# A change to a kernel

A Trainium2 kernel in raw Bass. Each change is traced through the code before it is run; then its result is given, and at the end why.

## The inputs

From the reference program:

~~~python
D_MODEL = 1024
BATCH = 1
SEQ = 128
DEPTH = 1
DEC_BATCH = 1
DEC_SEQ = 128
PAST_LEN = 128
GRID_W = 64
N_HEADS_ATT = 8
N_KV_HEADS = 2
GQA_GROUP = N_HEADS_ATT // N_KV_HEADS
DH_ATT = 64
D_ATT = N_HEADS_ATT * DH_ATT
ROPE_THETA = 10000.0
Q_BLOCK = 128
N_HEADS_M = 4
DH_M = 128
D_M = N_HEADS_M * DH_M
CHUNK = 128
D_MIX = D_ATT + D_M
N_GATE_COLS = 4 * N_HEADS_M
P_IN = D_ATT + 2 * N_KV_HEADS * DH_ATT + 4 * D_M + N_GATE_COLS
N_EXPERTS = 64
TOP_K = 8
N_GROUPS = 8
TOPK_GROUPS = 4
D_EXPERT = 256
ROUTED_SCALE = 2.5
TOKEN_BLOCK = 128
EPS = 1e-6
NEG_INIT = -1e30
kernel_name = "hybrid_mlstm_gqa_moe_diffusion_step"
_drawn_inputs = setup_inputs
def setup_inputs(seed: int = 0) -> dict:
    key = jax.random.key(seed)
    ks = jax.random.split(key, 32)
    nrm = lambda i, shape, s=1.0: jax.random.normal(ks[i], shape, jnp.float32) * s
    d = D_MODEL
    return {
        "x_prompt": nrm(0, (BATCH, SEQ, d)),
        "x_sample": nrm(1, (DEC_BATCH, DEC_SEQ, d)),
        "cache_attn_k": nrm(2, (DEC_BATCH, DEPTH, N_KV_HEADS, PAST_LEN, DH_ATT)),
        "cache_attn_v": nrm(3, (DEC_BATCH, DEPTH, N_KV_HEADS, PAST_LEN, DH_ATT)),
        "state_mlstm_c": nrm(4, (DEC_BATCH, DEPTH, 2, N_HEADS_M, DH_M, DH_M), 0.1),
        "state_mlstm_n": nrm(5, (DEC_BATCH, DEPTH, 2, N_HEADS_M, DH_M), 0.1),
        "state_mlstm_m": nrm(6, (DEC_BATCH, DEPTH, 2, N_HEADS_M), 0.5),
        "c": nrm(7, (DEC_BATCH, d)),
        "c_ctx": nrm(8, (d,)),
        "w_mod": nrm(9, (DEPTH, d, 6 * d), 0.3 * d ** -0.5),
        "b_mod": nrm(10, (DEPTH, 6 * d), 0.02),
        "norm1_w": 1.0 + nrm(11, (DEPTH, d), 0.05),
        "norm2_w": 1.0 + nrm(12, (DEPTH, d), 0.05),
        "w_in": nrm(13, (DEPTH, d, P_IN), d ** -0.5),
        "q_norm_w": 1.0 + nrm(14, (DEPTH, DH_ATT), 0.05),
        "k_norm_w": 1.0 + nrm(15, (DEPTH, DH_ATT), 0.05),
        "b_gates": nrm(16, (DEPTH, 2, 2, N_HEADS_M), 0.1) + jnp.array([0.0, 3.0], jnp.float32)[None, :, None, None],
        "m_norm_w": 1.0 + nrm(17, (DEPTH, D_M), 0.05),
        "w_out": nrm(18, (DEPTH, D_MIX, d), D_MIX ** -0.5),
        "router_w": nrm(19, (DEPTH, d, N_EXPERTS), d ** -0.5),
        "router_bias": nrm(20, (DEPTH, N_EXPERTS), 0.01),
        "w_gate": nrm(21, (DEPTH, N_EXPERTS, d, D_EXPERT), d ** -0.5),
        "w_up": nrm(22, (DEPTH, N_EXPERTS, d, D_EXPERT), d ** -0.5),
        "w_down": nrm(23, (DEPTH, N_EXPERTS, D_EXPERT, d), D_EXPERT ** -0.5),
        "ws_gate": nrm(24, (DEPTH, d, D_EXPERT), d ** -0.5),
        "ws_up": nrm(25, (DEPTH, d, D_EXPERT), d ** -0.5),
        "ws_down": nrm(26, (DEPTH, D_EXPERT, d), D_EXPERT ** -0.5),
    }
def setup_inputs(seed=0):
    import zlib
    import numpy as np
    out = dict(_drawn_inputs(seed))
    spreads = {}
    factors = {'cache_attn_k': 4.052,
     'cache_attn_v': 4.055,
     'state_mlstm_c': 5.06,
     'state_mlstm_n': 8.0,
     'state_mlstm_m': 7.33,
     'q_norm_w': 8.0,
     'm_norm_w': 8.0,
     'router_bias': 2.764}
    for name, (base, spread) in spreads.items():
        noise = np.random.default_rng([zlib.crc32(name.encode()), seed]).standard_normal(out[name].shape)
        drawn = base * np.exp(spread * noise) if base else spread * noise
        out[name] = __import__('jax').numpy.asarray(drawn.astype(out[name].dtype))
    for name, factor in factors.items():
        out[name] = (out[name] * factor).astype(out[name].dtype)
    return out
~~~

## The kernel

This version passes the check below. Parts that the changes do not touch are left out, as marked.

~~~python
from contextlib import ExitStack
import numpy as np
import concourse.bass as bass
from concourse import mybir
F32 = mybir.dt.float32
F32R = mybir.dt.float32r
I32 = mybir.dt.int32
ALU = mybir.AluOpType
ACT = mybir.ActivationFunctionType
AX = mybir.AxisListType
P = 128
NST = 2
D = 1024
KD = D // P
NH, NKV, DH = 8, 2, 64
GQ = NH // NKV
NM, DM = 4, 128
NE, TOPK, NG, TOPG = 64, 8, 8, 4
GE = NE // NG
FE = 256
JF = FE // P
# ... lines 22 to 30 left out
ROWS = 40
CAP = 64
ROUNDS = NST * P // CAP
EW = KD * FE
SLOT = 3 * EW
NSLOT = 4
# ... lines 37 to 39 left out
CH = 4096
def build(nc, t, o, overflow_at=CAP):
    ctx = ExitStack()
    with ctx:
        early = ExitStack()
        late = ExitStack()
        def sb(name, shape, dt=F32, where=ctx):
            return where.enter_context(nc.sbuf_tensor(name, shape, dt))
        def sem(name):
            return ctx.enter_context(nc.semaphore(name))
        def bc(ap, axis, shape):
            return ap.unsqueeze(axis).to_broadcast(shape)
        bank = [ctx.enter_context(nc.psum_tensor(f"bank{b}", [P, 512], F32)) for b in range(8)]
        filled = [sem(f"bank{b}_filled") for b in range(8)]
        drained = [sem(f"bank{b}_drained") for b in range(8)]
        def banks(text):
            return [(name, int(b), 1) for name, b in (item.split(":") for item in text.split())]
        plan = banks("rA0_0:4 rA0_1:5 cA0:6 xT0:0 xT1:1 xT2:2 xT3:3 rA1_0:7 rA1_1:4 cA1:5 "
# ... lines 58 to 61 left out
                     "qm1:7 km1:0 pv1:1 nd0_0:2 nd0_1:3 den0:4 st1:5 bm1_0:6 bm1_1:7 c0:0 c1:1 rg2_0:6 rg2_1:7 in_0:2 in_1:3 "
                     "gg1_0:4 gg1_1:5 gg1_2:6 gg1_3:7 nT:0 nd1_0:1 nd1_1:2 den1:3 hm0:4 y0_0:5 y0_1:6 hm1:7 "
# ... lines 64 to 67 left out
        where, fills, drains, before = {}, {}, {}, {}
# ... lines 69 to 74 left out
        def claim(name):
            if before[name]:
                nc.tensor.wait_ge(drained[where[name]], before[name])
            return bank[where[name]]
        def complete(name, ins):
            ins.then_inc(filled[where[name]], 1)
        def product(eng, name):
            eng.wait_ge(filled[where[name]], fills[name])
            return bank[where[name]]
# ... lines 84 to 91 left out
        ring = sb("ring", [P, NSLOT * SLOT])
# ... lines 93 to 102 left out
        ident = sb("ident", [P, P])
        ones = sb("ones", [P, P])
        ccol = sb("ccol", [P, NST, KD])
        cexp = sb("cexp", [P, NST, KD])
        crec = sb("crec", [P, NST, KD])
        csil = sb("csil", [P, KD, P // CT])
        bcol = sb("bcol", [P, 6, KD])
        ncol = sb("ncol", [P, 2, KD])
        modc = sb("modc", [P, 2, KD, NST])
        acol = sb("acol", [P, KD, NST])
        modc2 = sb("modc2", [P, 2, KD, NST])
        acol2 = sb("acol2", [P, KD, NST])
# ... lines 115 to 120 stand in the diff
        ptT = gb[:, :, :].rearrange("p a (h q) -> p a h q", h=NH)
        xlo = sb("xlo", [P, KD, NST * P], F32R, where=early)
        sq = sb("sq", [P, 640], where=early)
        ssq = sb("ssq", [P, 10], where=early)
# ... lines 125 to 150 stand in the diff
        dk = sb("dk", [P, 4 * NM, P], where=early)
        dec = dk[:, 0:2 * NM, :].rearrange("p (d h) q -> p d h q", d=2)
        kw = dk[:, 2 * NM:4 * NM, :].rearrange("p (d h) e -> p d h e", d=2)
        cst = proj[:, 0, QM:VM].rearrange("p (c e) -> p c e", e=DM)
        dens = sb("dens", [P, 4, 2 * NM], where=early)
        nst = sb("nst", [NH, P], where=early)
        hs = proj[:, :, QA:KA]
        og = proj[:, :, OM:PIN]
        mw = qT[:, :, :].rearrange("p a b -> p (a b)")
        hss = sb("hss", [P, 2, NM], where=early)
        early.close()
        ws = sb("ws", [P, SLOT], where=late)
        before_tok = sb("before_tok", [P, P], where=late)
        iota = sb("iota", [P, CAP], where=late)
        hhi = sb("hhi", [P, NST, KD, P], F32R, where=late)
        hlo = sb("hlo", [P, NST, KD, P], F32R, where=late)
        pone = sb("pone", [P, NST, 4, CAP], F32R, where=late)
        ptone = sb("ptone", [P, 2, NST * P], F32R, where=late)
        gslot = sb("gslot", [P, 2], where=late)
        xe = sb("xe", [P, KD, 4 * CAP], where=late)
        sil = sb("sil", [P, FE], where=late)
        act_e = sb("act_e", [P, FE], where=late)
        actT = sb("actT", [P, JF, 2 * CAP], where=late)
# ... lines 174 to 203 left out
        wsg_loaded, ws_loaded, rt_loaded = sem("wsg_loaded"), sem("ws_loaded"), sem("rt_loaded")
# ... lines 205 to 219 left out
        mw_loaded, state_out = sem("mw_loaded"), sem("state_out")
# ... lines 221 to 227 left out
        g_loaded = [sem(f"g_loaded{s}") for s in range(NSLOT)]
        u_loaded = [sem(f"u_loaded{s}") for s in range(NSLOT)]
        dn_loaded = [sem(f"dn_loaded{s}") for s in range(NSLOT)]
# ... lines 231 to 244 left out
        def chunk(c, *dims):
            return ring[:, (c % 4) * CH:(c % 4 + 1) * CH]
# ... lines 247 to 272 left out
        for i, parts in enumerate(loads):
            got[i % 4] += 16 * len(parts)
            need.append(got[i % 4])
        wout = ring[:, 4 * CH:4 * CH + 2 * CH].rearrange("p (k n) -> p k n", k=KD)
# ... lines 277 to 279 left out
        def proj_upper(c):
            w = CHUNKS[c][1]
            base = (c % 2) * CH
            return w_upper_over[:, base:base + KD * w].rearrange("p (k n) -> p k n", k=KD)
        def proj_rest(c):
            w = CHUNKS[c][1]
            base = (proj_chunk[c] % 4) * CH
            return w_rest_over[:, base:base + KD * w].rearrange("p (k n) -> p k n", k=KD)
# ... lines 288 to 295 left out
        def expert_tiles(s):
            base = s * SLOT
            return (ring[:, base:base + EW].rearrange("p (k f) -> p k f", k=KD),
                    ring[:, base + EW:base + 2 * EW].rearrange("p (k f) -> p k f", k=KD),
                    ring[:, base + 2 * EW:base + 3 * EW].rearrange("p (j n) -> p j n", j=JF))
# ... lines 301 to 305 left out
        def _(sp):
            def chunk_free(i):
                if isinstance(last_use[i], str):
                    product(sp, last_use[i])
                else:
                    sp.wait_ge(chunk_used, last_use[i])
            def load_chunk(i):
                if i >= 4:
                    chunk_free(i - 4)
                for src, off, w in loads[i]:
                    kk, n = src.shape[1], src.shape[2]
                    dst = chunk(i)[:, 0:kk * w].rearrange("p (k n) -> p k n", k=kk)[:, :, off:off + n]
                    sp.dma_start(dst, src).then_inc(chunk_loaded[i % 4], 16)
            sp.dma_start(ccol[:, 0, :], t["c_ctx"].rearrange("(p k) -> p k", k=KD)).then_inc(c_loaded, 16)
            sp.dma_start(ccol[:, 1, :], t["c"][0].rearrange("(p k) -> p k", k=KD)).then_inc(c_loaded, 16)
            for i in range(N_LOADS):
                if i == mod_first["A1"]:
                    sp.dma_start(xt[:, 0, :], t["x_prompt"][0]).then_inc(x_loaded, 16)
                    sp.dma_start(xt[:, 1, :], t["x_sample"][0]).then_inc(x_loaded, 16)
                if i == mod_first["g2"]:
# ... lines 326 to 355 stand in the diff
            with sp.Fori(0, NE // NSLOT - 1) as g:
                refill(g * NSLOT + NSLOT, g * (NSLOT // 2))
            sp.wait_ge(cnt_ready, 1)
            cnt = sp.value_load(cint[0:1, 0:1], min_val=0, max_val=NST * P)
            for r in range(1, ROUNDS):
                with sp.If(cnt > r * overflow_at):
                    with sp.Fori(0, NE // NSLOT) as g:
                        refill(g * NSLOT, g * (NSLOT // 2) + (r * NE - NSLOT) // 2)
            for i, (n, s) in enumerate(((1, 0), (1, 1), (0, 0), (0, 1))):
                w = slice(512 * n, 512 * n + 512)
                sp.wait_ge(final_ready[s], i // 2 + 1)
                sp.dma_start(o["y_sample" if s else "y_prompt"][0][:, w], outb[:, s, w]).then_inc(out_done, 16)
            sp.wait_ge(out_done, 64)
        @block.gpsimd
        def _(pool):
# ... lines 371 to 373 left out
            pool.affine_select(out=ident[:, :], in_=ident[:, :], compare_op=ALU.not_equal, fill=1.0, base=0,
# ... lines 375 to 377 left out
            for s in range(NST):
                for r in [P // CT * c + s for c in range(CT)] + [BROW]:
                    ins = pool.affine_select(out=pick[:, s, :], in_=pick[:, s, :], compare_op=ALU.not_equal, fill=1.0,
                                             base=-r, pattern=[[0, P]], channel_multiplier=1)
# ... lines 382 to 387 left out
            for j in range(2):
                pool.dma_start(kdup[:, 1, :, j, :], t["cache_attn_k"][0, 0].rearrange("h t d -> t h d")).then_inc(qk_loaded, 16)
            pool.dma_start(vcache[:, :, :], t["cache_attn_v"][0, 0].rearrange("h t d -> t h d")).then_inc(qk_loaded, 16)
# ... lines 391 to 393 left out
            for d in range(2):
                pool.dma_start(m0[32 * d + NM:32 * d + 2 * NM, :],
# ... lines 396 to 401 left out
            chain(pool.memset(mask[:, :, :], 0.0))
            pool.affine_select(out=mask[:, 0, :], in_=mask[:, 0, :], compare_op=ALU.is_ge, fill=NEG, base=0,
                               pattern=[[1, P]], channel_multiplier=-1).then_inc(const_masks, 1)
            pool.affine_select(out=mask[:, 1, :], in_=mask[:, 1, :], compare_op=ALU.is_ge, fill=NEG, base=0,
                               pattern=[[-1, P]], channel_multiplier=1).then_inc(const_masks, 1)
            pool.dma_start(n0r[:, :], t["state_mlstm_n"][0, 0].rearrange("a h d -> (a h) d")).then_inc(cm_loaded, 16)
            pool.dma_start(c0[:, :, :], t["state_mlstm_c"][0, 0].rearrange("a h d e -> d (a h) e")).then_inc(cm_loaded, 16)
            pool.wait_ge(kout_ready, 1)
            pool.dma_start(o["new_attn_k"][0, 0].rearrange("h t d -> t h d"),
                           proj[:, 0, KA:VA].rearrange("p (h d) -> p h d", h=NKV)).then_inc(state_out, 16)
            pool.dma_start(o["new_attn_v"][0, 0].rearrange("h t d -> t h d"),
                           proj[:, 0, VA:GT].rearrange("p (h d) -> p h d", h=NKV)).then_inc(state_out, 16)
            pool.wait_ge(rows_in, 1)
            for d in range(2):
                pool.dma_start(o["new_mlstm_m"][0, 0, d].rearrange("(h a) -> h a", a=1),
                               mlast[32 * d:32 * d + NM, 1:2]).then_inc(state_out, 16)
            product(pool, "s1_3")
# ... lines 419 to 422 left out
            pool.dma_start(o["new_mlstm_c"][0, 0].rearrange("a h d e -> d (a h) e"), cst[:, :, :]).then_inc(state_out, 16)
            evacuated(pool, "nT")
            pool.dma_start(o["new_mlstm_n"][0, 0].rearrange("a h d -> (a h) d"), nst[:, :]).then_inc(state_out, 16)
            pool.wait_ge(x1_ready, 4)
            pool.wait_ge(state_out, 16 * 6)
            chain(pool.memset(before_tok[:, :], 1.0))
            pool.affine_select(out=before_tok[:, :], in_=before_tok[:, :], compare_op=ALU.is_gt, fill=0.0, base=0,
                               pattern=[[1, P]], channel_multiplier=-1).then_inc(late_consts, 1)
            pool.iota(iota[:, :], [[1, CAP]], base=0, channel_multiplier=0,
                      allow_small_or_imprecise_dtypes=True).then_inc(late_consts, 1)
            chain(pool.memset(tri[:, :, :], 1.0))
            pool.affine_select(out=tri[:, :, :], in_=tri[:, :, :], compare_op=ALU.is_gt, fill=0.0, base=0,
                               pattern=[[1, NG], [-1, NG]], channel_multiplier=0).then_inc(late_consts, 1)
            for i, n in enumerate((1, 0)):
# ... lines 437 to 440 left out
        def _(pe):
            mm = nc.tensor.matmul
            def chunk_ready(i):
                pe.wait_ge(chunk_loaded[i % 4], need[i])
            def mod_rows(name):
                ps = [claim(f"r{name}_{n}") for n in range(2)]
                for a in range(2):
# ... lines 448 to 450 left out
                    for n in range(2):
                        for c in range(CT):
                            r = P // CT * c
                            ins = mm(ps[n][r:r + P // CT, :], csil[:, 4 * a + c, :], w[:, c, 512 * n:512 * n + 512],
# ... lines 455 to 459 left out
            def mod_columns(name, buf):
# ... lines 461 to 464 left out
                for k in range(KD):
                    ins = mm(ps[:, NST * k:NST * k + NST], rsb[0:BROW, buf, k::KD], pick[0:BROW, :, 0],
                             start=True, stop=True)
                complete(prod, ins)
            def mod_spread(name, buf):
# ... lines 470 to 472 left out
                for s in range(NST):
                    for n in range(2):
                        ps = claim(f"g{name}_{2 * s + n}")
                        ins = mm(ps[:, :], pick[:, s, :], rsb[:, buf, 512 * n:512 * n + 512], start=True, stop=True)
# ... lines 477 to 484 left out
            def project(c):
# ... lines 486 to 493 left out
                for s in range(NST):
                    ps = claim(f"pj{c}_{s}")
                    tok = slice(s * P, s * P + P)
                    for k in range(KD):
                        if c == 0:
                            if k % 4 == 0:
                                evacuated(pe, f"xT{s + k // 2}")
                            ins = mm(ps[:, 0:w], hT[:, k, tok], wv[:, k, :], start=(k == 0), stop=(k == KD - 1))
                            continue
                        mm(ps[:, 0:w], xhi[:, k, tok], proj_upper(c)[:, k, :], start=(k == 0), stop=False)
                        mm(ps[:, 0:w], xhi[:, k, tok], proj_rest(c)[:, k, :], start=False, stop=False)
                        ins = mm(ps[:, 0:w], xlo[:, k, tok], proj_upper(c)[:, k, :], start=False, stop=(k == KD - 1))
# ... lines 506 to 602 left out
            def m_initial():
                for d in range(2):
                    ps = claim(f"in_{d}")
                    for h in range(NM):
                        ins = mm(ps[:, h * DM:h * DM + DM], qmT[:, h, :], c0[:, d * NM + h, :], start=True, stop=True)
                    complete(f"in_{d}", ins)
            def m_out_transposes(s):
                pe.wait_ge(hm_ready, s + 1)
                ps = claim(f"hm{s}")
                for h in range(NM):
                    ins = nc.tensor.transpose(ps[:, h * P:h * P + P], hs[:, s, h * DM:h * DM + DM], ident[:, :])
# ... lines 614 to 627 left out
            for q in range(2):
                ins = nc.tensor.transpose(ps[0:ROWS, q * P:q * P + P], gi[:, q, :], ident[:, :])
# ... lines 630 to 637 left out
            for i, r in enumerate((3, 5, 6, 7)):
                nc.tensor.transpose(ps[:, i * ROWS:(i + 1) * ROWS], rows[:, r, :], ident[0:ROWS, 0:ROWS])
            ins = nc.tensor.transpose(ps[:, 4 * ROWS:4 * ROWS + NH], n0r[:, :], ident[0:NH, 0:NH])
# ... lines 641 to 674 left out
            for s in range(NST):
                evacuated(pe, f"hm{s}")
                for n in range(2):
                    ps = claim(f"y{s}_{n}")
                    tok, w = slice(s * P, s * P + P), slice(512 * n, 512 * n + 512)
                    for k in range(KD):
                        if (s, n, k) == (0, 1, KD - 3):
                            m_out_transposes(1)
                        mm(ps[:, :], mixed_hi[:, k, tok], wout_hi[:, k, w], start=(k == 0), stop=False)
                        mm(ps[:, :], mixed_hi[:, k, tok], wout_lo[:, k, w], start=False, stop=False)
                        ins = mm(ps[:, :], xlo[:, k, tok], wout_hi[:, k, w], start=False, stop=(k == KD - 1))
# ... lines 686 to 690 left out
            for s in range(NST):
                for k in range(KD):
                    if k % 4 == 0:
                        evacuated(pe, f"x2T{s + k // 2}")
                    ins = mm(ps[:, s * NE:(s + 1) * NE], hT[:, k, s * P:s * P + P], rw[:, k, :],
# ... lines 696 to 703 left out
            def shared_product(ps, off):
                w = ws[:, off:off + EW].rearrange("p (k f) -> p k f", k=KD)
                for j in range(JF):
                    for k in range(KD):
                        ins = mm(ps[:, j * 256:(j + 1) * 256], w[:, k, j::JF], hT[:, k, :], start=(k == 0), stop=(k == KD - 1))
                return ins
            pe.wait_ge(wsg_loaded, 16)
# ... lines 711 to 713 left out
            mm(ps[:, 0:NE], before_tok[:, :], chosen[:, 0, :], start=True, stop=True)
            mm(ps[:, NE:2 * NE], ones[:, :], chosen[:, 0, :], start=True, stop=False)
            mm(ps[:, NE:2 * NE], before_tok[:, :], chosen[:, 1, :], start=False, stop=True)
            mm(ps[:, 2 * NE:3 * NE], ones[:, :], chosen[:, 0, :], start=True, stop=False)
            ins = mm(ps[:, 2 * NE:3 * NE], ones[:, :], chosen[:, 1, :], start=False, stop=True)
            complete("pos", ins)
            acc = [[bank[0], bank[1]], [bank[2], bank[3]]]
            for name in ("hb1_0", "hb1_1", "sg"):
                evacuated(pe, name)
            def shared_up(gathers):
                pe.wait_ge(x_copied, gathers)
                pe.wait_ge(ws_loaded, 32)
                shared_product(bank[7], EW).then_inc(su_filled, 1)
                pe.wait_ge(sact_ready, 1)
            def shared_down():
                wd = ws[:, 2 * EW:].rearrange("p (j n) -> p j n", j=JF)
                for s in range(NST):
                    for n in range(2):
                        for j in range(JF):
                            mm(acc[s][n][:, :], sact[:, j, s * P:s * P + P], wd[:, j, 512 * n:512 * n + 512],
                               start=False, stop=False, skip_group_check=True)
            def gather(q, group):
                if q == 0:
                    pe.wait_ge(one_ready, group + 1)
                    pe.wait_ge(posm_ready, 1)
                if q == 3:
                    pe.wait_ge(x_copied, group * 4 + 1)
                ps = bank[(7, 4, 5, 7)[q]]
                for k in range(2):
                    for i, (s, h) in enumerate(((0, hhi), (0, hlo), (1, hhi), (1, hlo))):
                        ins = mm(ps[:, k * 256:k * 256 + 256], h[:, s, 2 * q + k, :],
                                 pone[:, s, :, :].rearrange("p a b -> p (a b)"), start=(i == 0), stop=(i == 3))
                ins.then_inc(x_filled, 1)
            def slots_to_tokens(par, e):
                ps = bank[6 - par]
                one = [pone[:, s, 2 * par:2 * par + 2, :].rearrange("p a b -> p (a b)").bitcast(F32) for s in range(NST)]
                for s in range(NST):
                    nc.tensor.transpose(ps[:, s * P:s * P + P], one[s], ident[:, :])
# ... lines 752 to 774 stand in the diff
                    pe.wait_ge(y_hi, n_pair * 2 + (i + 1))
                    pe.wait_ge(y_lo, n_pair * 2 + (i + 1))
                    for s in range(NST):
                        for y in (yhi, ylo):
                            ins = mm(acc[s][n][:, :], ptone[:, par, s * P:s * P + P], y[:, n, :],
                                     start=(first and y is yhi), stop=False, skip_group_check=True)
                ins.then_inc(c_used, 1)
            def down(par, n_pair, n_load, group, last):
                for i, n in enumerate((1, 0)):
                    if i == 0:
                        for j in range(2):
                            pe.wait_ge(dn_loaded[2 * par + j], n_load * 16 + 16)
                        pe.wait_ge(a_copied, n_pair + 1)
                        if par == 0:
                            pe.wait_ge(t_copied, n_pair + 2)
                        elif not last:
                            pe.wait_ge(x_copied, group * 4 + 7)
                    for f in range(JF):
                        for j in range(2):
                            wdn = expert_tiles(2 * par + j)[2]
                            ins = mm(bank[4 + n][j * CAP:(j + 1) * CAP, :], actT[:, f, j * CAP:(j + 1) * CAP],
                                     wdn[:, f, 512 * n:512 * n + 512], start=(f == 0), stop=(f == JF - 1))
                    ins.then_inc(y_filled, 1)
            def activations_turned(n_pair):
                pe.wait_ge(e_act, n_pair + 1)
                for f in range(JF):
                    ins = nc.tensor.transpose(bank[6][:, f * P:f * P + P], act_e[:, f::JF], ident[:, :])
                ins.then_inc(a_filled, 1)
            def group_of_four(e, n_pair, group, n_load, before=True, starts=False, last=False):
                gate_up(0, n_pair, n_load, group)
                if before:
                    combine(1, n_pair - 1)
# ... lines 807 to 813 stand in the diff
                activations_turned(n_pair + 1)
                if not last:
                    for q in range(1, 4):
                        gather(q, group + 1)
                pe.wait_ge(a_copied, n_pair + 2)
                if not last:
                    slots_to_tokens(0, e + 4)
                down(1, n_pair + 1, n_load, group, last)
            def all_pairs(r):
                pairs, groups = r * (NE // 2), r * (NE // 4)
                if r == 0:
                    pe.wait_ge(hhi_ready, 1)
# ... lines 826 to 843 left out
                group_of_four(4 * g, 2 * g + pairs, g + groups, g + groups, last=True)
# ... lines 845 to 854 left out
        def _(act):
# ... lines 856 to 870 left out
            def layer_input(prefix, a, b):
                for n in (1, 3):
                    ps = product(act, f"{prefix}{n}")
# ... lines 874 to 878 left out
            def copy_out(name, dst, cols_=slice(0, 512), src_shape=None, **kw_):
                ps = product(act, name)
# ... lines 881 to 884 left out
            def rows_out(name, buf):
                ps = product(act, f"r{name}_1")
# ... lines 887 to 896 left out
            def upper_weights(c):
                act.wait_ge(chunk_loaded[proj_chunk[c] % 4], need[proj_chunk[c]])
                if c > 2:
                    product(act, f"pj{c - 2}_1")
# ... lines 901 to 904 left out
            def softmax_exp(s):
                nk = (s + 1) * P
                per = 512 // nk
                for h in range(NH):
# ... lines 909 to 914 left out
                    ins = A(pw[:, h * nk:(h + 1) * nk], bank[where[name]][:, (h % per) * nk:(h % per + 1) * nk], ACT.Exp,
                            bias=mx[:, s, h:h + 1], scale=DH ** -0.5, accum_out=rs[:, s, h:h + 1])
# ... lines 917 to 933 left out
            A(rows[:, 1, :], rows[:, 1, :], ACT.Exp, scale=-1.0).then_inc(lf_exp, 1)
            act.wait_ge(lf_exp, 1)
            A(rows[:, 1, :], rows[:, 1, :], ACT.Ln, bias=1.0).then_inc(lf_ln, 1)
# ... lines 937 to 940 left out
            for d in range(2):
                r0 = 32 * d
                A(rows[r0:r0 + 8, 5, :], rows[r0:r0 + 8, 3, :], ACT.Exp, bias=mlast[r0:r0 + 8, 0:1])
            A(rows[:, 6, :], rows[:, 6, :], ACT.Exp, scale=-1.0)
            A(rows[:, 7, :], rows[:, 4, :], ACT.Exp, bias=m0[:, :]).then_inc(rows_exp, 1)
# ... lines 946 to 950 left out
            copy_out("qm0", qmT[:, :, :].rearrange("p a b -> p (a b)"))
# ... lines 952 to 955 left out
            copy_out("st0", stS[:, :, :].rearrange("p a b -> p (a b)"))
            proj_out(5)
            product(act, "cM0")
# ... lines 959 to 966 left out
            def heads_transposed(s):
                ps = product(act, f"hm{s}")
                drain(f"hm{s}", A(mixed_hi[:, 4:8, s * P:s * P + P], ps[:, :].rearrange("p (a b) -> p a b", a=4), ACT.Copy))
            def upper_wout(half):
                if half == 0:
                    act.wait_ge(wout_loaded, 16)
                    product(act, "rm1_1")
# ... lines 974 to 979 left out
            copy_out("qm1", qmT[:, :, :].rearrange("p a b -> p (a b)"))
# ... lines 981 to 984 left out
            copy_out("st1", stS[:, :, :].rearrange("p a b -> p (a b)"))
# ... lines 986 to 990 left out
            for d in range(2):
                copy_out(f"c{d}", cst[:, NM * d:NM * d + NM, :].rearrange("p a b -> p (a b)"))
            product(act, "cM1")
            rows_out("g2", 1)
            for d in range(2):
                ps = product(act, f"in_{d}")
                for h in range(NM):
                    ins = A(kw[:, d, h, :], ps[:, h * DM:h * DM + DM], ACT.Copy,
                            scale=cols[:, 3, 32 * d + NM + h:32 * d + NM + h + 1])
                drain(f"in_{d}", ins)
            for i in range(4):
                copy_out(f"gg1_{i}", gb[:, i // 2, 512 * (i % 2):512 * (i % 2) + 512])
            heads_transposed(0)
            head_root(1)
            heads_transposed(1)
            token_norm(1)
            act.wait_ge(x1_ready, 4)
# ... lines 1008 to 1013 stand in the diff
            act.sem_inc(drained[where["rt"]], 1)
            for s in range(NST):
                for a in range(2):
                    ps = product(act, f"hb{s}_{a}")
                    drain(f"hb{s}_{a}", A(hhi[:, s, 4 * a:4 * a + 4, :], ps[:, :].rearrange("p (a b) -> p a b", a=4), ACT.Copy))
            ps = product(act, "sg")
            drain("sg", A(ssil[:, :, :], ps[:, :].rearrange("p (a b) -> p a b", a=JF), ACT.Silu))
            def gathered(group):
                for q in range(4):
                    act.wait_ge(x_filled, group * 4 + (q + 1))
                    A(xe[:, 2 * q:2 * q + 2, :], bank[(7, 4, 5, 7)[q]][:, :].rearrange("p (a b) -> p a b", a=2),
                      ACT.Copy).then_inc(x_copied, 1)
            def pair(par, n_pair, group, last=False):
                act.wait_ge(e_filled, n_pair + 1)
                A(sil[:, :], bank[6][:, 0:FE], ACT.Silu).then_inc(e_silu, 1)
                if par == 1 and not last:
                    gathered(group + 1)
                for i, n in enumerate((1, 0)):
                    act.wait_ge(y_filled, n_pair * 2 + (i + 1))
                    A(yhi[:, n, :], bank[4 + n][:, :], ACT.Copy, scale=gslot[:, par:par + 1]).then_inc(y_hi, 1)
            def all_pairs(r):
                pairs, groups = r * (NE // 2), r * (NE // 4)
                gathered(groups)
                with act.Fori(0, NE // 4 - 1) as it:
                    for par in range(2):
                        pair(par, it * 2 + (par + pairs), it + groups)
                for par in range(2):
                    pair(par, NE // 2 - 2 + par + pairs, groups + NE // 4 - 1, last=True)
# ... lines 1042 to 1049 left out
        def _(dve):
# ... lines 1051 to 1067 left out
            def rows_out(name, buf):
                ps = product(dve, f"r{name}_0")
                drain(f"r{name}_0", V.tensor_copy(rsb[0:BROW, buf, 0:512], ps[0:BROW, :]))
            def mod_vector(name, q, j, mc):
                ps = product(dve, name)
# ... lines 1073 to 1079 left out
            def layer_input(prefix, a, b):
                for n in (0, 2):
                    ps = product(dve, f"{prefix}{n}")
# ... lines 1083 to 1102 left out
            def proj_out(c):
                lo, w = CHUNKS[c]
                ps = product(dve, f"pj{c}_0")
                drain(f"pj{c}_0", V.tensor_copy(proj[:, 0, lo:lo + w], ps[:, 0:w]))
            def qk_norm(s):
# ... lines 1108 to 1110 left out
                qh = qk.rearrange("p (h d) -> p h d", d=DH)
                chain(V.tensor_tensor(sq[:, :], qk, qk, ALU.mult))
                chain(V.tensor_reduce(ssq[:, :], sq[:, :].rearrange("p (h d) -> p h d", d=DH), AX.X, ALU.add))
                V.tensor_scalar(ssq[:, :], ssq[:, :], 1.0 / DH, EPS, ALU.mult, ALU.add).then_inc(qk_ms, 1)
                dve.wait_ge(qk_sd, s + 1)
                chain(V.reciprocal(rsq[:, :], rsq[:, :]))
                chain(V.tensor_tensor(qh, qh, bc(rsq[:, :], 2, [P, 10, DH]), ALU.mult))
                if s == 0:
                    dve.wait_ge(qk_loaded, 16 * 6)
                V.tensor_tensor(qh[:, 0:NH, :], qh[:, 0:NH, :], bc(wqk[:, 0, :], 1, [P, NH, DH]), ALU.mult)
                chain(V.tensor_tensor(qh[:, NH:10, :], qh[:, NH:10, :], bc(wqk[:, 1, :], 1, [P, NKV, DH]), ALU.mult))
                if s == 0:
                    V.sem_inc(kout_ready, 1)
                else:
# ... lines 1125 to 1132 left out
                    chain(V.tensor_tensor(qh, qh, bc(rope[:, 0, :], 1, [P, 10, DH]), ALU.mult))
                    chain(V.tensor_tensor(qk, qk, sq[:, :], ALU.add))
                    dve.wait_ge(filled[where["ak0"]], fills["ak0"])
                for j in range(2):
                    ins = V.tensor_copy(kdup[:, 0, :, j, :], qh[:, NH:10, :])
                ins.then_inc(qk_ready, 1)
            def mixed_rest(name, s):
                ps = product(dve, name)
# ... lines 1141 to 1144 left out
            def gate_rows():
                ps = product(dve, "gatesT")
                V.tensor_copy(rows[:, 0, :], ps[0:ROWS, 0:P])
                drain("gatesT", V.tensor_copy(rows[:, 2, :], ps[0:ROWS, P:2 * P]))
                evacuated(dve, "gatesT")
                V.scalar_tensor_tensor(out=rows[:, 1, :], in0=rows[:, 2, :], scalar=-1.0, in1=rows[:, 2, :],
                                       op0=ALU.mult, op1=ALU.max).then_inc(lf_abs, 1)
            def gate_scans():
                dve.wait_ge(lf_ln, 1)
                chain(V.scalar_tensor_tensor(out=rows[:, 1, :], in0=rows[:, 2, :], scalar=0.0, in1=rows[:, 1, :],
                                             op0=ALU.min, op1=ALU.subtract))
                one = ones[0:8, :]
                V.tensor_tensor_scan(rows[0:8, 2, :], one, rows[0:8, 1, :], 0.0, ALU.mult, ALU.add)
                chain(V.tensor_tensor_scan(rows[32:40, 2, ::-1], ones[32:40, :], rows[32:40, 1, ::-1], 0.0, ALU.mult, ALU.add))
                chain(V.tensor_tensor(rows[:, 3, :], rows[:, 0, :], rows[:, 2, :], ALU.subtract))
                dve.wait_ge(ml_loaded, 48)
                V.tensor_tensor_scan(rows[0:8, 4, :], rows[0:8, 3, :], rows[0:8, 3, :], m0[0:8, :], ALU.max, ALU.max)
                chain(V.tensor_tensor_scan(rows[32:40, 4, ::-1], rows[32:40, 3, ::-1], rows[32:40, 3, ::-1], m0[32:40, :],
# ... lines 1163 to 1168 left out
                V.tensor_copy(mlast[32:40, 0:1], rows[32:40, 4, 0:1]).then_inc(rows_in, 1)
# ... lines 1170 to 1201 left out
            def decay_scores(s):
                evacuated(dve, f"st{s}")
                for d in range(2):
                    dve.wait_ge(dexp_ready, 2 * s + d + 1)
                    V.tensor_tensor(dec[:, d, :, :], dec[:, d, :, :], stS[:, :, :], ALU.mult).then_inc(d_ready, 1)
            def heads_out(s):
# ... lines 1208 to 1224 left out
                if s == 1:
                    for d in range(2):
                        evacuated(dve, f"in_{d}")
                        ps = product(dve, f"nd{s}_{d}")
                        chain(V.tensor_tensor(kw[:, d, :, :], kw[:, d, :, :], ps[:, :].rearrange("p (h e) -> p h e", h=NM), ALU.add))
                tmp = sq[:, 0:512].rearrange("p (h e) -> p h e", h=NM)
                out = hs[:, s, :].rearrange("p (h e) -> p h e", h=NM)
                for d in range(2):
                    num = product(dve, f"nd{s}_{d}")[:, :].rearrange("p (h e) -> p h e", h=NM) if s == 0 else kw[:, d, :, :]
                    ins = V.tensor_tensor(out if d == 0 else tmp, num, bc(dens[:, 3, 4 * d:4 * d + 4], 2, [P, NM, DM]), ALU.mult)
# ... lines 1235 to 1245 left out
                V.tensor_scalar(hss[:, 0, :], hss[:, 0, :], 1.0 / DM, EPS, ALU.mult, ALU.add).then_inc(h_ms, 1)
                dve.wait_ge(h_sd, s + 1)
                chain(V.reciprocal(hss[:, 1, :], hss[:, 1, :]))
                chain(V.tensor_tensor(out, out, bc(hss[:, 1, :], 2, [P, NM, DM]), ALU.mult))
# ... lines 1250 to 1254 left out
            V.memset(rows[:, :, :], 0.0)
# ... lines 1256 to 1274 left out
            qh1 = qk1.rearrange("p (h d) -> p h d", d=DH)
            chain(V.tensor_tensor(sq[:, :], qk1, qk1, ALU.mult))
            chain(V.tensor_reduce(ssq[:, :], sq[:, :].rearrange("p (h d) -> p h d", d=DH), AX.X, ALU.add))
            V.tensor_scalar(ssq[:, :], ssq[:, :], 1.0 / DH, EPS, ALU.mult, ALU.add).then_inc(qk_ms, 1)
# ... lines 1279 to 1281 left out
            ps = product(dve, "ak0")
            for g in range(NKV):
                ins = V.tensor_copy(kT[:, g, 0, :], ps[:, 2 * g * P:2 * g * P + P])
# ... lines 1285 to 1288 left out
            ps = product(dve, "cols")
            V.tensor_copy(cols[:, :, :].rearrange("p a b -> p (a b)"), ps[:, 0:4 * ROWS])
            drain("cols", V.tensor_copy(n0c[:, :], ps[:, 4 * ROWS:4 * ROWS + NH]))
            dve.wait_ge(qk_sd, 2)
            chain(V.reciprocal(rsq[:, :], rsq[:, :]))
            chain(V.tensor_tensor(qh1, qh1, bc(rsq[:, :], 2, [P, 10, DH]), ALU.mult))
            V.tensor_tensor(qh1[:, 0:NH, :], qh1[:, 0:NH, :], bc(wqk[:, 0, :], 1, [P, NH, DH]), ALU.mult)
            chain(V.tensor_tensor(qh1[:, NH:10, :], qh1[:, NH:10, :], bc(wqk[:, 1, :], 1, [P, NKV, DH]), ALU.mult))
# ... lines 1297 to 1303 left out
            chain(V.tensor_tensor(qh1, qh1, bc(rope[:, 0, :], 1, [P, 10, DH]), ALU.mult))
            chain(V.tensor_tensor(qk1, qk1, sq[:, :], ALU.add))
            for j in range(2):
                ins = V.tensor_copy(kdup[:, 0, :, j, :], qh1[:, NH:10, :])
# ... lines 1308 to 1310 left out
            copy_out("ak1", kT[:, :, :, :].rearrange("p a b c -> p (a b c)"))
            ps = product(dve, "km0")
            drain("km0", V.tensor_scalar(kmT[:, :, :].rearrange("p a b -> p (a b)"), ps[:, :], DM ** -0.5, None, ALU.mult))
# ... lines 1314 to 1320 left out
            product(dve, "pj5_1")
            evacuated(dve, "cols")
            for d in range(2):
                for h in range(NM):
                    V.tensor_scalar(kw[:, d, h, :], proj[:, 0, KM + h * DM:KM + h * DM + DM],
                                    cols[:, 1, 32 * d + h:32 * d + h + 1], DM ** -0.5, ALU.mult, ALU.mult)
# ... lines 1327 to 1334 left out
            ps = product(dve, "km1")
            drain("km1", V.tensor_scalar(kmT[:, :, :].rearrange("p a b -> p (a b)"), ps[:, :], DM ** -0.5, None, ALU.mult))
# ... lines 1337 to 1345 left out
            ps = product(dve, "nT")
            drain("nT", V.tensor_copy(nst[:, :], ps[0:NH, 0:P]))
            dve.wait_ge(o_sig, 2)
            mixed_rest("hm0", 0)
            heads_out(1)
            mixed_rest("hm1", 1)
            for s in range(NST):
                for n in range(2):
                    evacuated(dve, f"gg1_{2 * s + n}")
                    ps = product(dve, f"y{s}_{n}")
                    w = slice(512 * n, 512 * n + 512)
                    ins = V.tensor_tensor(gb[:, s, w], ps[:, :], gb[:, s, w], ALU.mult)
                    drain(f"y{s}_{n}", ins)
                    evacuated(dve, f"y{s}_{n}")
# ... lines 1360 to 1365 stand in the diff
            for s in range(NST):
                for g in range(NG):
                    ins = V.max(b8[:, s, g, :], bi[:, s, g * GE:(g + 1) * GE])
            chain(ins)
            chain(V.tensor_tensor(gs[:, :, :], b8[:, :, :, 0], b8[:, :, :, 1], ALU.add))
            for s in range(NST):
                mine = bc(gs[:, s, :], 2, [P, NG, NG])
                other = bc(gs[:, s, :], 1, [P, NG, NG])
                V.tensor_tensor(gcmp[:, 0, :, :], other, mine, ALU.is_gt)
                chain(V.tensor_tensor(gcmp[:, 1, :, :], other, mine, ALU.is_equal))
                chain(V.tensor_tensor(gcmp[:, 1, :, :], gcmp[:, 1, :, :], tri[:, :, :], ALU.mult))
                chain(V.tensor_tensor(gcmp[:, 0, :, :], gcmp[:, 0, :, :], gcmp[:, 1, :, :], ALU.add))
# ... lines 1378 to 1387 left out
            for s in range(NST):
                for a in range(2):
                    ps = product(dve, f"hb{s}_{a}")
# ... lines 1391 to 1397 left out
            def one_hots(e):
                V.tensor_tensor(pone[:, :, :, :].rearrange("p s e c -> p e s c"),
                                bc(iota[:, :], 1, [P, 8, CAP]).rearrange("p (a b) c -> p a b c", a=4),
                                bc(posm[:, bass.ds(e, 4), :], 3, [P, 4, NST, CAP]), ALU.is_equal).then_inc(one_ready, 1)
            ps = product(dve, "pos")
# ... lines 1403 to 1419 left out
            def turned(par, n_pair):
                ps = bank[6 - par]
                dve.wait_ge(t_filled, n_pair + 1)
                V.tensor_copy(ptone[:, par, :], ps[:, 0:256])
                V.tensor_copy(gslot[0:CAP, par:par + 1], ps[0:CAP, 256:257])
                V.tensor_copy(gslot[CAP:P, par:par + 1], ps[CAP:P, 257:258]).then_inc(t_copied, 1)
            def pair(par, e, n_pair, last=False):
                dve.wait_ge(e_silu, n_pair + 1)
                V.tensor_tensor(act_e[:, :], bank[6][:, FE:2 * FE], sil[:, :], ALU.mult).then_inc(e_act, 1)
                dve.wait_ge(a_filled, n_pair + 1)
                V.tensor_copy(actT[:, :, :].rearrange("p a b -> p (a b)"), bank[6][:, 0:JF * 2 * CAP]).then_inc(a_copied, 1)
                if par == 0 or not last:
                    turned(1 - par, n_pair + 1)
                for i, n in enumerate((1, 0)):
                    dve.wait_ge(y_hi, n_pair * 2 + (i + 1))
                    V.scalar_tensor_tensor(out=ylo[:, n, :], in0=bank[4 + n][:, :], scalar=gslot[:, par:par + 1],
                                           in1=yhi[:, n, :].bitcast(F32), op0=ALU.mult, op1=ALU.subtract).then_inc(y_lo, 1)
                if par == 0 and not last:
                    one_hots(e + 4)
            def shared_act():
                dve.wait_ge(su_filled, 1)
                evacuated(dve, "sg")
                V.tensor_tensor(sact[:, :, :], bank[7][:, :].rearrange("p (a b) -> p a b", a=JF), ssil[:, :, :],
                                ALU.mult).then_inc(sact_ready, 1)
            def all_pairs(r):
                pairs = r * (NE // 2)
                if r:
                    dve.wait_ge(one_ready, r * (NE // 4))
                    V.tensor_scalar(posm[:, :, :], posm[:, :, :], -float(CAP), None, ALU.add).then_inc(posm_ready, 1)
# ... lines 1449 to 1452 left out
                for lo, hi in [(0, SPANS[0][1])] + SPANS[1:]:
                    if r == 0 and lo == SPANS[1][0]:
                        shared_act()
                    with dve.Fori(lo, hi) as it:
                        for par in range(2):
                            pair(par, it * 4, it * 2 + (par + pairs))
                for par in range(2):
                    pair(par, NE - 4, NE // 2 - 2 + par + pairs, last=True)
# ... lines 1461 to 1468 left out
            for n in (1, 0):
                for s in range(NST):
                    w = slice(512 * n, 512 * n + 512)
                    V.tensor_tensor(outb[:, s, w], bank[2 * s + n][:, :], gb[:, s, w], ALU.mult).then_inc(scaled, 1)
# ... lines 1473 to 1475 left out
_OUTS = [("y_prompt", (1, P, D)), ("y_sample", (1, P, D)), ("new_attn_k", (1, 1, NKV, P, DH)),
         ("new_attn_v", (1, 1, NKV, P, DH)), ("new_mlstm_c", (1, 1, 2, NM, DM, DM)),
         ("new_mlstm_n", (1, 1, 2, NM, DM)), ("new_mlstm_m", (1, 1, 2, NM))]
def rope_table():
    tok = np.arange(P)
    nf = DH // 4
    inv = np.float32(THETA) ** (-np.arange(nf, dtype=np.float32) / nf)
    table = np.zeros((P, 2, 2, 2, nf), np.float32)
    for axis, where in enumerate((tok // GRID_W, tok % GRID_W)):
# ... lines 1485 to 1487 left out
    return table.reshape(P, 2, DH)
# ... lines 1489 to 1504 left out
~~~

## The check

Each version is built for the chip and then run in the instruction-level simulator with its race detector on. The run must end, and the outputs must be finite and agree with the reference within bounds. A version can fail by a data race, a semaphore race, a deadlock, NaN or inf, wrong values, a read of memory that it has not written, or a refusal by the build. The simulator fills memory that was never written with NaN and refuses most reads of bytes that still belong to an earlier tile.

## Change 1, to the kernel above

~~~diff
--- before.py
+++ after.py
@@ -115,6 +115,15 @@
         ss = sb("ss", [P, 2, NST])
         rstd = sb("rstd", [P, 2, NST])
         xn = sb("xn", [P, KD * NST * P])
+        kdup = sb("kdup", [P, 2, NKV, 2, DH], where=early)
+        vcache = sb("vcache", [P, NKV, DH], where=early)
+        kT = sb("kT", [P, NKV, 2, P], where=early)
+        rows = sb("rows", [ROWS, 8, P], where=early)
+        c0 = sb("c0", [P, 2 * NM, DM], where=early)
+        mask = sb("mask", [P, 2, P], where=early)
+        qmT = sb("qmT", [P, NM, P], where=early)
+        kmT = sb("kmT", [P, NM, P], where=early)
+        stS = sb("stS", [P, NM, P], where=early)
         proj = sb("proj", [P, NST, PIN], where=early)
         xnv = xn[:, :].rearrange("p (s k q) -> p s k q", s=NST, k=KD)
         pw = xn
@@ -125,26 +134,17 @@
         rsq = sb("rsq", [P, 10], where=early)
         wqk = sb("wqk", [P, 2, DH], where=early)
         rope = sb("rope", [P, 2, DH], where=early)
-        kdup = sb("kdup", [P, 2, NKV, 2, DH], where=early)
-        vcache = sb("vcache", [P, NKV, DH], where=early)
         qT = sb("qT", [P, GQ, P], where=early)
-        kT = sb("kT", [P, NKV, 2, P], where=early)
         mx = sb("mx", [P, NST, NH], where=early)
         rs = sb("rs", [P, NST, NH], where=early)
         rr = sb("rr", [P, NST, NH], where=early)
         bg = sb("bg", [P, 2, 2, NM], where=early)
         gi = sb("gi", [P, 2, ROWS], where=early)
-        rows = sb("rows", [ROWS, 8, P], where=early)
         m0 = sb("m0", [ROWS, 1], where=early)
         mlast = sb("mlast", [ROWS, 2], where=early)
         cols = sb("cols", [P, 4, ROWS], where=early)
         n0r = sb("n0r", [NH, P], where=early)
         n0c = sb("n0c", [P, NH], where=early)
-        c0 = sb("c0", [P, 2 * NM, DM], where=early)
-        mask = sb("mask", [P, 2, P], where=early)
-        qmT = sb("qmT", [P, NM, P], where=early)
-        kmT = sb("kmT", [P, NM, P], where=early)
-        stS = sb("stS", [P, NM, P], where=early)
         over_dk = ExitStack()
         xhi = sb("xhi", [P, KD, NST * P], F32R, where=over_dk)
         over_dk.close()
@@ -326,30 +326,41 @@
                     product(sp, "pj5_1")
                     sp.dma_start(wout, t["w_out"][0].rearrange("(k p) n -> p k n", p=P)).then_inc(wout_loaded, 16)
                 load_chunk(i)
-            def load_gate_up(s, e):
+            def load_gate(s, e):
                 sp.dma_start(ring[:, s * SLOT:s * SLOT + EW], gate_dram[e]).then_inc(g_loaded[s], 16)
+            def load_up(s, e):
                 sp.dma_start(ring[:, s * SLOT + EW:s * SLOT + 2 * EW], up_dram[e]).then_inc(u_loaded[s], 16)
             def load_down(s, e):
                 sp.dma_start(ring[:, s * SLOT + 2 * EW:(s + 1) * SLOT], down_dram[e]).then_inc(dn_loaded[s], 16)
             for i in range(N_LOADS - 4, N_LOADS):
                 chunk_free(i)
-            load_gate_up(0, 0)
+            load_gate(0, 0)
+            load_gate(1, 1)
+            load_up(0, 0)
             load_down(0, 0)
+            product(sp, "den1")
+            sp.dma_start(ws[:, 0:EW], t["ws_gate"][0].rearrange("(p k) f -> p (k f)", k=KD)).then_inc(wsg_loaded, 16)
+            sp.dma_start(ws[:, EW:2 * EW], t["ws_up"][0].rearrange("(p k) f -> p (k f)", k=KD)).then_inc(ws_loaded, 16)
             product(sp, "y1_1")
             sp.wait_ge(state_out, 16 * 6)
             sp.wait_ge(drained[where["y1_1"]], drains["y1_1"])
+            load_up(1, 1)
+            load_down(1, 1)
+            for s in (2, 3):
+                load_gate(s, s)
+            for s in (2, 3):
+                load_up(s, s)
+            for s in (2, 3):
+                load_down(s, s)
             sp.wait_ge(x1_ready, 4)
-            sp.dma_start(ws[:, 0:EW], t["ws_gate"][0].rearrange("(p k) f -> p (k f)", k=KD)).then_inc(wsg_loaded, 16)
-            for s in range(1, NSLOT):
-                load_gate_up(s, s)
-                load_down(s, s)
-            sp.dma_start(ws[:, EW:2 * EW], t["ws_up"][0].rearrange("(p k) f -> p (k f)", k=KD)).then_inc(ws_loaded, 16)
             sp.dma_start(ws[:, 2 * EW:3 * EW], t["ws_down"][0].rearrange("(p j) n -> p (j n)", j=JF)).then_inc(ws_loaded, 16)
             def refill(e0, done):
                 for pr in range(NSLOT // 2):
                     sp.wait_ge(e_filled, done + (pr + 1))
                     for s in (2 * pr, 2 * pr + 1):
-                        load_gate_up(s, e0 + s)
+                        load_gate(s, e0 + s)
+                    for s in (2 * pr, 2 * pr + 1):
+                        load_up(s, e0 + s)
                     sp.wait_ge(y_filled, done * 2 + (2 * pr + 2))
                     for s in (2 * pr, 2 * pr + 1):
                         load_down(s, e0 + s)
@@ -752,23 +763,19 @@
                 for s in range(NST):
                     ins = mm(ps[:, 256:258], one[s], gate[:, s, bass.ds(e, 2)], start=(s == 0), stop=(s == 1))
                 ins.then_inc(t_filled, 1)
-            def gate_up(par, n_pair, n_load, group, apart=False):
+            def gate_up(par, n_pair, n_load, group):
                 if par == 0:
                     pe.wait_ge(x_copied, group * 4 + 4)
                     pe.wait_ge(t_copied, n_pair + 1)
-                for part in ((0, 1), (1, 2)) if apart else ((0, 2),):
+                for part, loaded in enumerate((g_loaded, u_loaded)):
                     for j in range(2):
-                        if part[0] == 0:
-                            pe.wait_ge(g_loaded[2 * par + j], n_load * 16 + 16)
-                        if part[1] == 2:
-                            pe.wait_ge(u_loaded[2 * par + j], n_load * 16 + 16)
+                        pe.wait_ge(loaded[2 * par + j], n_load * 16 + 16)
                     for k in range(KD):
                         for j in range(2):
-                            base = (2 * par + j) * SLOT
-                            w = ring[:, base:base + 2 * EW].rearrange("p (g k f) -> p k g f", g=2, k=KD)
+                            w = expert_tiles(2 * par + j)[part]
                             slots = slice((2 * par + j) * CAP, (2 * par + j + 1) * CAP)
-                            ins = mm(bank[6][j * CAP:(j + 1) * CAP, part[0] * FE:part[1] * FE], xe[:, k, slots],
-                                     w[:, k, part[0]:part[1], :], start=(k == 0), stop=(k == KD - 1))
+                            ins = mm(bank[6][j * CAP:(j + 1) * CAP, part * FE:(part + 1) * FE], xe[:, k, slots],
+                                     w[:, k, :], start=(k == 0), stop=(k == KD - 1))
                 ins.then_inc(e_filled, 1)
             def combine(par, n_pair, first=False):
                 for i, n in enumerate((1, 0)):
@@ -807,7 +814,7 @@
                 activations_turned(n_pair)
                 slots_to_tokens(1, e + 2)
                 down(0, n_pair, n_load, group, last)
-                gate_up(1, n_pair + 1, n_load, group, apart=last)
+                gate_up(1, n_pair + 1, n_load, group)
                 combine(0, n_pair, starts)
                 if not last:
                     gather(0, group + 1)
@@ -1008,6 +1015,7 @@
             for i in range(4):
                 copy_out(f"gg2_{i}", gb[:, i // 2, 512 * (i % 2):512 * (i % 2) + 512])
             layer_input("x2T", acol2, modc2)
+            act.wait_ge(state_out, 16 * 6)
             ps = product(act, "rt")
             A(sc[:, :, :].rearrange("p s e -> p (s e)"), ps[:, 0:2 * NE], ACT.Sigmoid).then_inc(score_ready, 1)
             act.wait_ge(score_ready, 1)
@@ -1360,6 +1368,7 @@
                     V.tensor_tensor(xt[:, s, w], xt[:, s, w], gb[:, s, w], ALU.add).then_inc(x1_ready, 1)
             token_norm(1)
             layer_input("x2T", acol2, modc2)
+            dve.wait_ge(state_out, 16 * 6)
             dve.wait_ge(score_ready, 1)
             dve.wait_ge(late_consts, 3)
             chain(V.tensor_tensor(bi[:, :, :], sc[:, :, :], bc(rb[:, :], 1, [P, NST, NE]), ALU.add))
~~~

### Trace

1. Hunks in order.
 - Allocation: `kdup`, `vcache`, `kT`, `rows`, `c0`, `mask`, `qmT`, `kmT`, `stS` move ahead of `proj` in `early`.
 - SP: `load_gate_up` splits in two. Gate 1 loads before `product(sp, "y1_1")`. The first two thirds of `ws` load after `product(sp, "den1")`, and slots 1 to 3 no longer wait for `x1_ready`. `refill` issues gates, then ups.
 - PE: `gate_up` always runs gate then up, on bank 6, and `apart` is gone from the signature and its call.
 - ACT and DVE: one `wait_ge(state_out, 16 * 6)` each before the router scores.

2. Byte offsets from the start of `early`, per partition:
 - `kdup` 0–2048, `vcache` to 2560, `kT` to 4608
 - `rows` to 8704, `c0` to 12800, `mask` to 13824
 - `qmT` to 15872, `kmT` to 17920, `stS` to 19968
 - `proj`, at 2·2832·4 = 22656 bytes, to 42624

 `ws` starts at 0: gate 0–8192, up 8192–16384, down 16384–24576. The gate and up thirds cover `kdup` through the first 512 bytes of `kmT`, and never touch `stS` or `proj`. The moved tiles are only permuted, so `dk`, `dens`, `nst` and `hss` keep their places and the total does not grow.

3. Is every reader of bytes 0–16384 finished when `den1` is filled?
 - `in_0` and `in_1` read `qmT` and `c0`. `in_1` is on bank 3, where the plan puts it before `den1:3`. `in_0` is on bank 2 and is issued ahead of `in_1` by the loop in `m_initial`.
 - `st1` is earlier in the plan, so its reads of `qmT` and `kmT` precede too.
 - The Trainium skill's TensorE page says that MATMULs start and complete in program order. The `den1` increment therefore covers all of these, and any read of `qmT` by `den1` itself.

4. Attention tiles. `kT` and `vcache` feed the score and `pv1` products, and `pv1:1` stands before `nd0_0` in the plan. `kdup` feeds the `ak` transposes, also earlier. The DMAs that wrote `kdup` and `vcache` were awaited in full by `dve.wait_ge(qk_loaded, 16 * 6)`, so no late landing can overwrite `ws`.

5. `rows`. ACT exponentials write rows 5, 6 and 7 and raise `rows_exp`; PE transposes rows 3, 5, 6 and 7 into `cols`. The DVE copies into `mlast` end with `rows_in`. The `new_mlstm_m` DMA reads `mlast`, not `rows`. `bm1_0` and `bm1_1`, whatever they read, are PE products planned before `den1`. Printed code after that, `heads_out(1)` and the `in_{d}` drains, takes `cols`, `kw` and `dens`, none below 16384.

6. `mask`. Its consumer lines are left out. Decay of sample 1 must precede `dexp_ready`, then `decay_scores(1)`, whose `d_ready` feeds the sample-1 numerator and denominator products. The exact wait of `den1` on `d_ready` is unseen, but data flow through `dec` demands it. Nothing printed contradicts this order.

7. Does the down third race? It covers `kmT`'s tail, `stS` and part of `proj`, and is issued after `sp.wait_ge(state_out, 16 * 6)` and `sp.wait_ge(x1_ready, 4)`. The output DMAs number 1 + 1 + 2 + 1 + 1 = 6, so 96 is the full count. `stS` and `hs` have their last readers before `y1_1`. The order holds.

8. Other late tiles over the shifted `proj`: `before_tok` at 24576, `iota` at 25088, `hhi` 25344–33536, `hlo` to 41728, `pone` to 43776. `before_tok` and `iota` follow Pool's own `state_out` wait. `hhi` is written by ACT after its new wait, and `hlo` and `pone` by DVE after its new wait. `mlast` now lies near 57 KB, where late tiles from the omitted lines may sit; the score and routing writes printed also follow those waits. Where `rw` lives and who loads it is left out, so a clash there cannot be judged.

9. Could the new waits hang? The last `state_out` DMA needs `evacuated(pool, "nT")`. DVE drains `nT` before `heads_out(1)`, far ahead of its new wait; ACT's `c0` and `c1` copies are also earlier in its stream. Pool's `x1_ready` wait comes after the DMAs are issued. No cycle. On SP, `den1` needs nothing that SP issues later, since every chunk and `wout` is already issued.

10. Ring regions in floats: slot 0 is 0–6144, gate 1 is 6144–8192, up 1 is 8192–10240, down 1 reaches 12288, slots 2 and 3 reach 24576. Chunks 0 and 1 cover 0–8192, `wout` covers 16384–24576. Gate 1 lies wholly in chunk 1, freed by the `chunk_free` loop over the last four loads. Could `wout_hi` occupy 6144–8192? Its lines are left out. Slot 0 was already loaded before `y1_1`, so 0–6144 is excluded, and stopping the early load exactly at 8192 fits a copy starting at chunk 2.

11. Slots 1 to 3 without `x1_ready`: apart from gate 1, they follow `product(sp, "y1_1")` and its drain. `y1_1` is the last output-projection product, so `wout_hi` and `wout_lo` are dead. Beyond that drain, `x1_ready` adds only the last add on `gb` and `xt`, which are outside the ring.

12. `gate_up` on bank 6. For part 0 and k = 0, j = 0 writes partitions 0–63 and j = 1 writes 64–127, with `start=True` in separate quadrants. k runs to 7, then part 1 starts at columns 256–512. The Trainium skill's PSUM page says that such a start clears the bits of the whole bank in those quadrants, but not the data. Part 0 is complete by then, so its sums survive. Shapes: `xe` [128, 64] against `w[:, k, :]` [128, 256], output [64, 256]; legal.

13. Loads against waits. Trip 0 waits `g_loaded` 16 on slots 0 and 1, then `u_loaded` 16. A middle trip with `n_load` 7 waits 128, as does the eighth load of each slot. Trip 15 waits 256. `refill` still waits for `e_filled`, raised after the up part, so neither weight is overwritten while read. Each semaphore has one DMA per slot per trip, and the next is issued only after PE consumed the last. `ws_loaded` is awaited only at its full 32 and `wsg_loaded` at 16.

14. Weighing. No failure follows from the printed lines. The riskiest new access is the early `ws` gate and up DMA over `rows`, `c0`, `mask` and `qmT`; `product(sp, "den1")` closes it through PE order and the plan. The residue is the unseen placement of `wout_hi` and `rw`, and of `mask`'s last reader. The forecast is a pass.

Verdict before the run: it passes the check (chance of passing: 84 in 100).

### Result

The version passed the check.

## Why change 1 passed

A near version failed with a data race:

~~~text
RaceCondition: Single-core race (core 0)
WRITE(hhi) without proper synchronization with prior op READ(proj) that updates state_out to 80, but this WRITE only waited on state_out >= 64. The prior op is SDMA packets on SWDGE queue 0 (qPoolDynamic) engines 0,1,2,3,4,5,6,7,8,9,10,11,12,13,14,15 (#20 on engine 0).
Prior Instruction I-475 :  PL DMACopy wait:S[bank1_drained]>=10 out=[dt.float32@out_new_mlstm_c_set:[[128, 128], [16384, 8], [1, 128]]] in=[dt.float32@proj_set+784:[[5664, 128], [128, 8], [1, 128]]] queue=qPoolDynamic mode=Copy oob_is_err=True cce_op=AluOpType.bypass single_packet=False ant_dge_precooked=False  update:S[state_out]+=16
[cut]
~~~

From that version to this one:

~~~diff
--- before.py
+++ after.py
@@ -1016,4 +1016,5 @@
                 copy_out(f"gg2_{i}", gb[:, i // 2, 512 * (i % 2):512 * (i % 2) + 512])
             layer_input("x2T", acol2, modc2)
+            act.wait_ge(state_out, 16 * 6)
             ps = product(act, "rt")
             A(sc[:, :, :].rearrange("p s e -> p (s e)"), ps[:, 0:2 * NE], ACT.Sigmoid).then_inc(score_ready, 1)
@@ -1368,4 +1369,5 @@
             token_norm(1)
             layer_input("x2T", acol2, modc2)
+            dve.wait_ge(state_out, 16 * 6)
             dve.wait_ge(score_ready, 1)
             dve.wait_ge(late_consts, 3)
~~~

The weak spot is the moved `proj`. With nine tiles ahead of it, `proj` starts at byte 19968 of `early`, so `cst`, from float 784, occupies 23104–27200. `hhi` occupies 25344–33536, an overlap of 1856 bytes. The `new_mlstm_c` DMA still reads `cst` there while ACT can reach its `hhi` copies. In the earlier kernel `proj` ended at 22656, below `hhi`, so no such wait was needed.

The near version shows it: WRITE(hhi) against READ(proj) by the DMA that takes `state_out` to 80, with only 64 waited for. The two runs differ in the ACT and DVE lines `wait_ge(state_out, 16 * 6)`. The ACT one stands before the `hhi` copies on that queue and asks for 96, the sum of all six output DMAs, so the fifth has finished. The rule comes from the message, and the Trainium skill's DMA page agrees that only the full increment means the transfer is complete.

By the printed lines DVE also gets this order through `score_ready`, which ACT raises after its wait; the ACT line alone was not run. The early `ws` thirds end at 16384, below `stS` and `proj`, and follow `product(sp, "den1")`. The down third, which does reach `cst`, follows SP's own wait for 96.

The trace in hindsight. The forecast was right. Step 8 decided it, with step 2's offsets and step 7's count of six DMAs: it placed `hhi` at 25344–33536 over the shifted `proj` and closed it with ACT's new wait. It did not work out that `cst` ends at 27200, which gives the exact overlap behind the near run's report. Steps 6, 8 and 10 leaned on left-out lines: the last reader of `mask`, the place of `rw`, and `wout_hi`, where step 10 inferred a fit. The pass settles these doubts for the simulator's schedule and checker, and settles nothing about a chip.

To carry over. When tiles are reordered in a region whose bytes later tiles reuse, recompute which old tile each later tile now covers, and check that every first writer is ordered, by its own wait or through another engine's, after the full count of any output DMA still reading those bytes.
